# A change to a kernel

A Trainium2 kernel in raw Bass. Each change is traced through the code before it is run; then its result is given, and at the end why.

## The inputs

From the reference program:

~~~python
D_MODEL = 1024
BATCH = 1
SEQ = 512
DEPTH = 1
HEAD_DIM = 64
RWKV_HEADS = 16
RWKV_DIM = RWKV_HEADS * HEAD_DIM
DECAY_LORA = 64
AAA_LORA = 64
GATE_LORA = 160
GN_EPS = HEAD_DIM * 1e-5
RWKV_IN = 3 * RWKV_DIM + DECAY_LORA + AAA_LORA + GATE_LORA
DIL_GROUPS = ((128, 1), (512, 4), (2048, 16))
HEADS_PER_GROUP = 4
ATTN_HEADS = 3 * HEADS_PER_GROUP
ATTN_DIM = ATTN_HEADS * HEAD_DIM
ATTN_OUT_DIM = HEADS_PER_GROUP * HEAD_DIM
IN_SPLITS = (RWKV_DIM, RWKV_DIM, RWKV_DIM, DECAY_LORA, AAA_LORA, GATE_LORA,
             ATTN_DIM, ATTN_DIM, ATTN_DIM, D_MODEL, D_MODEL)
N_IN = RWKV_IN + 3 * ATTN_DIM + 2 * D_MODEL
MEM_LEN = 256
XATTN_HEADS = 4
XATTN_HEAD_DIM = D_MODEL // XATTN_HEADS
FFN_DIM = 4 * D_MODEL
NORM_EPS = 1e-6
DEPTH_2 = 2
F_WIDTH = D_MODEL
F_GROUP_DIM = 128
F_GROUPS = F_WIDTH // F_GROUP_DIM
RET_HEADS = 4
RET_DK = D_MODEL // RET_HEADS
RET_DV = D_MODEL // RET_HEADS
RET_QK = RET_HEADS * RET_DK
RET_V = RET_HEADS * RET_DV
CHUNK = 128
N_MOD = 6
def setup_inputs(seed=0):
    out = dict(first_inputs(seed))
    for name, value in second_inputs(seed + 1).items():
        if name != "x":
            out[name + "_2"] = value
    return out
def setup_inputs(seed=0):
    import zlib
    import numpy as np
    out = dict(_drawn_inputs(seed))
    spreads = {}
    factors = {'norm_mix_g': 3.945,
     'w2': 3.452,
     'a0': 4.133,
     'k_k': 5.35,
     'k_a': 3.173,
     'gn_w': 8.0,
     'gn_b': 8.0,
     'norm_x_g': 8.0,
     'norm_mem_g': 8.0,
     'norm_ffn_g': 3.089,
     'norm1_g_2': 7.319,
     'norm2_g_2': 6.045,
     'conv_b_2': 6.457,
     'final_g_2': 2.843}
    for name, (base, spread) in spreads.items():
        noise = np.random.default_rng([zlib.crc32(name.encode()), seed]).standard_normal(out[name].shape)
        drawn = base * np.exp(spread * noise) if base else spread * noise
        out[name] = __import__('jax').numpy.asarray(drawn.astype(out[name].dtype))
    for name, factor in factors.items():
        out[name] = (out[name] * factor).astype(out[name].dtype)
    return out
~~~

## The kernel

This version passes the check below. Parts that the changes do not touch are left out, as marked.

~~~python
import itertools
from contextlib import ExitStack
import numpy as np
import concourse.bass as bass
from concourse import mybir
P = 128
F32 = mybir.dt.float32
F32R = mybir.dt.float32r
ALU = mybir.AluOpType
ACT = mybir.ActivationFunctionType
AX_X = mybir.AxisListType.X
D = 1024
# ... lines 13 to 16 left out
CH = 64
NC = S // CH
# ... lines 19 to 38 left out
    at, out = 0, {}
# ... lines 40 to 49 left out
TABLE = [("ident", 128), ("ones", 128), ("heads", 128), ("centre", 128), ("strict", 64), ("incl", 64), ("level", 6 * 64),
# ... lines 51 to 62 left out
        self.tiles, self.stages, self.source, self.conv, self.splits, self.gates = [], {}, [], [], {}, {}
# ... lines 64 to 67 left out
    def plain(self, name, weight, layer, col, n, row=0, k=KT, src="A1"):
        start, per = len(self.tiles), UNIT // P
# ... lines 70 to 89 left out
        at = {}
# ... lines 91 to 100 left out
        def add(at, key, weight, col, src, order=range(KT)):
# ... lines 102 to 134 left out
            self.tiles[t]["bank"] = BANKS - 1
    def place(self):
        on, uses, nxt = {}, [0] * BANKS, 0
# ... lines 138 to 168 left out
        p.tiles[t]["bank"] = j % (BANKS - 1)
# ... lines 170 to 182 left out
        p.tiles[t]["bank"] = 3 * j
    for j, t in enumerate(range(*p.stages["x_q"])):
        p.tiles[t]["bank"] = (2, 1, 0, 3)[j % 4]
    p.split("n_ffn", "A1", 8, "x_q")
    before = "x_out"
# ... lines 188 to 191 left out
        before = f"down{c}"
# ... lines 193 to 206 left out
        before = f"ret_out{l}"
# ... lines 208 to 214 left out
def build_program(nc, plan, ap, out):
    tiles, stages, conv, splits = plan.tiles, plan.stages, plan.conv, plan.splits
# ... lines 217 to 230 left out
    with ctx:
# ... lines 232 to 234 left out
        def sem(name):
            if name not in sems:
                sems[name] = ctx.enter_context(nc.semaphore(name))
            return sems[name]
# ... lines 239 to 260 left out
        psum = ctx.enter_context(nc.psum_tensor("bank", [P, 8, 512], F32))
# ... lines 262 to 279 left out
        ident, ones, heads, centring, strict, incl, ident_c, reset, quads = (
            tab(n) for n in ("ident", "ones", "heads", "centre", "strict", "incl", "ident_c", "reset", "quads"))
# ... lines 282 to 295 left out
        AR0 = take(NC, 2, CH)
        GATES_AT = free_at[0]
        HC = NC // 2
        free_at[0] += 4 * S
        TRI, LAB, LAK = (take(HC, 2, CH) for _ in range(3))
        PX, TRIT = (take(NC, CH) for _ in range(2))
        AZ = take(NC, 2, CH)
        KT_, VT_, MRK = (take(HC, 2, CH) for _ in range(3))
        RBB = take(HC, 2 * 2, CH)
        TAZ = take(HC, 2, P)
# ... lines 306 to 312 left out
        AR1 = take(NC, 2, CH)
        MCX = take(NC, CH)
        take(NC * CH)
        BK, KK_, NP_, SC_ = (take(NC, CH) for _ in range(4))
        free_at[0] = 5 * KT * S // 4 + 3 * S
        YT, YSQ, BO1 = (take(S) for _ in range(3))
        arena = main_arena
        ARs, BOs = (AR0, AR1), (BO0, BO1)
# ... lines 321 to 356 left out
        def waves(n, rows=P):
# ... lines 358 to 425 left out
            return tiles[t]["bank"]
        def evacuated(eng, t):
            eng.wait_ge(sem(f"bank_free{bank_of(t)}"), tiles[t]["use"])
        def all_evacuated(eng, stage):
            for t in tiles[stages[stage][1] - 1]["on"].values():
# ... lines 431 to 483 left out
        STEPS = [("aB", "v"), ("bM", "v"), ("X0", "a"), ("P1", "v"), ("kM", "v"), ("D1", "v"), ("tV", "a"),
# ... lines 485 to 487 left out
                 ("scan", "v"), ("Y", "a")]
# ... lines 489 to 495 left out
        def emptied(eng, name, p):
            e, n = EMPTIED[name, p]
            eng.wait_ge(sem("rw_emptied_" + e), n)
        def made(eng, name, p):
            early = 1 if name == "aB" and p else 0
            late = 1 if name == "Y" and p + 1 < PAIRS else 0
# ... lines 502 to 504 left out
        def in_columns(name, p, w):
            return slot_of(name, p)[:, :, 0:4 * w].rearrange("p b (d s) -> p b d s", s=w)
        def by_token(x):
            return x.rearrange("p d h s -> p h d s")
        def by_head(x):
            return x.rearrange("p (d r) s -> p r d s", r=2)
        HALVES = slice(0, CH), slice(CH, P)
        def state(c):
            return SC_[:, c, :] if c > 1 else NP_[:, 0, :]
# ... lines 514 to 635 left out
        def _(pool):
            done = [0]
            def low_weights(end):
                for u in range(done[0], min(end, n_units)):
# ... lines 640 to 649 left out
                    for c in range(0, UNIT, UNIT // 4):
# ... lines 651 to 653 left out
                        ins = nc.gpsimd.tensor_tensor(w_lo[:, k, cols], weights_of(u)[:, cols], w_hi[:, k, cols].bitcast(F32),
# ... lines 655 to 658 left out
                done[0] = max(done[0], min(end, n_units))
# ... lines 660 to 677 left out
        def _(pe):
# ... lines 679 to 773 left out
            def sum_last(name, n=S):
# ... lines 775 to 778 left out
                for c in range(n // P):
                    cols = slice(c * P, (c + 1) * P)
                    nc.tensor.matmul(banks[5][:, c:c + 1], square_sum[:, cols], ones[:, 0:1], start=(c == 0), stop=False,
                                     skip_group_check=True)
                pe.wait_ge(sem("sq_ready"), s + 1)
                for c in range(n // P):
                    cols = slice(c * P, (c + 1) * P)
                    mm = nc.tensor.matmul(banks[5][:, c:c + 1], squares[:, s % 2, cols], ones[:, 0:1], start=False,
                                          stop=True, skip_group_check=True)
                mm.then_inc(sem("sq_used"), 1)
            def sum_half(name, h):
# ... lines 790 to 793 left out
                for c in chunks:
                    nc.tensor.matmul(o[:, c:c + 1], square_sum[:, c * P:(c + 1) * P], ones[:, 0:1],
                                     start=(c == chunks[0]), stop=False, skip_group_check=True)
                pe.wait_ge(sem("sq_ready"), s + 1)
                for c in chunks:
                    mm = nc.tensor.matmul(o[:, c:c + 1], squares[:, s % 2, c * P:(c + 1) * P], ones[:, 0:1],
                                          start=False, stop=True, skip_group_check=True)
                mm.then_inc(sem("sq_used"), 1)
            def sum_first_half(name):
                pe.wait_ge(sem("sq_used"), half_square(name, KT - 1, 0) + 1)
                pe.wait_ge(sem("stats_ready"), requests[0])
                for c in range(TC // 2):
                    mm = nc.tensor.matmul(half_bank(0)[:, c:c + 1], square_sum[:, c * P:(c + 1) * P], ones[:, 0:1],
                                          start=(c == 0), stop=True, skip_group_check=True)
                if name == "final":
                    pe.wait_ge(sem("scaled_sq_used"), FULL + TAIL)
                    for c in range(TC // 2):
                        mm = nc.tensor.matmul(half_bank(0)[:, TC + c:TC + c + 1], scaled_square_sum[:, c * P:(c + 1) * P],
                                              ones[:, 0:1], start=(c == 0), stop=True, skip_group_check=True)
                mm.then_inc(sem("first_half_summed"), 1)
            def sum_second_half(norm):
                sum_half(norm, 1)
                if norm == "final":
# ... lines 817 to 819 left out
                    for c in chunks:
                        nc.tensor.matmul(half_bank(1)[:, TC + c:TC + c + 1], scaled_square_sum[:, c * P:(c + 1) * P],
                                         ones[:, 0:1], start=(c == chunks[0]), stop=False, skip_group_check=True)
                    pe.wait_ge(sem("scaled_sq_ready"), s + 1)
                    for c in chunks:
                        mm = nc.tensor.matmul(half_bank(1)[:, TC + c:TC + c + 1], scaled_squares[:, s % 2, c * P:(c + 1) * P],
                                              ones[:, 0:1], start=False, stop=True, skip_group_check=True)
# ... lines 827 to 857 left out
            def opening_unscaled(name, split):
                t0 = stages[name][0]
                for k in range(KT):
                    for t in range(t0, t0 + 3):
                        tile(t, splits[split][0], only=k)
                    if k == 4:
                        pe.wait_ge(sem("sq_used"), squares_before("ffn") + KT)
                        pe.wait_ge(sem("stats_ready"), requests[0])
                        for c in range(TC):
                            mm = nc.tensor.matmul(banks[5][:, c:c + 1], square_sum[:, c * P:(c + 1) * P], ones[:, 0:1],
                                                  start=(c == 0), stop=True, skip_group_check=True)
# ... lines 869 to 871 left out
            def spread_residual():
                r = requests[0] - 2
                for c in range(TC):
                    mm = nc.tensor.transpose(banks[7][:, c * P:(c + 1) * P],
                                             rsqrt(r + c // 2)[:, c % 2:c % 2 + 1].to_broadcast([P, P]), ident)
                mm.then_inc(sem("residual_spread"), 1)
            def spread(bank, n=S, first=0):
# ... lines 879 to 881 left out
                for c in range(n // P):
                    mm = nc.tensor.transpose(bank[:, c * P:(c + 1) * P],
                                             rsqrt(r)[:, first + c:first + c + 1].to_broadcast([P, P]), ident)
# ... lines 885 to 901 left out
            def gated_stage(name, one, other, done=0):
                for t in range(stages[name][0] + done, stages[name][1]):
# ... lines 904 to 957 left out
            def turn(it):
                pe.wait_ge(sem("att_p"), it + 1)
                pe.wait_ge(sem("att_scored"), min(it + 2, 2 * TC))
                for b, at, w in turned_banks(it):
                    for n in range(at, at + w, P):
                        e, k = divmod(n, att_width(it))
                        mm = nc.tensor.transpose(banks[b][:, n - at:n - at + P], SCS[it % 2][:, e, k:k + P], ident)
                mm.then_inc(sem("att_t"), 1)
            def weigh(it):
                m, c = it // TC, it % TC
                pe.wait_ge(sem("att_turned"), it + 1)
                if c == 0:
                    all_evacuated(pe, f"v{m}")
                if it == TC:
                    pe.wait_ge(sem("tmp_ready"), splits["y_attn"][0] + 1)
                bl = att_blocks(it)
                for n, (g, kc) in enumerate(bl):
                    for e in range(2):
                        at, k = 384 * m + P * g + 64 * e, e * att_width(it) + n * P
                        mm = nc.tensor.matmul(banks[7][64 * e:64 * (e + 1), c * P:(c + 1) * P], VT[:, kc, at:at + 64],
                                              PT[:, k:k + P], start=(n == 0), stop=(n == len(bl) - 1))
                mm.then_inc(sem("att_y"), 1)
            def next_blocks(i, blocks):
                for k in blocks:
                    tile(stages["rkv1"][0] + i, splits["n_mix"][0], only=k)
            slot(0, 0)
            for it in range(2 * TC + 1):
                if it < 2 * TC:
                    scores(it)
                    if it:
                        slot(it, 0)
                else:
                    next_blocks(0, range(0, 2))
                if it:
                    turn(it - 1)
                if it < 2 * TC:
                    slot(it, 1)
                else:
                    next_blocks(0, range(2, 6))
                if it:
                    weigh(it - 1)
                if it < 2 * TC:
                    slot(it, 2)
            pe.wait_ge(sem("ld_masks"), 16)
            def start_group(name, p):
                n = STEP_NO[name, p] - 2
                if n >= 0:
                    emptied(pe, *STEP_AT[n])
                return slot_of(name, p)
            def to_tokens(name, p, lhs, rhs, w=CH):
                o = start_group(name, p)
                for d in range(NC // 2):
                    for h in range(2):
                        for r in range(2):
                            mm = nc.tensor.matmul(o[HALVES[r], h, w * d:w * (d + 1)], lhs(HALVES[h], 2 * d + r),
                                                  rhs(HALVES[h], 2 * d + r), start=True, stop=True)
                mm.then_inc(sem("rw_made"), 1)
            def to_heads(name, p, *terms, w=CH):
                o = start_group(name, p)
                for d in range(NC // 2):
                    for i, (lhs, rhs) in enumerate(terms):
                        for r in range(2):
                            for h in range(2):
                                mm = nc.tensor.matmul(o[HALVES[h], r, w * d:w * (d + 1)], lhs(HALVES[r], d, h),
                                                      rhs(HALVES[r], d, h), start=(i == 0), stop=(i == len(terms) - 1))
                mm.then_inc(sem("rw_made"), 1)
            def turned(name, p, src):
                o = start_group(name, p)
                for d in range(NC // 2):
                    mm = nc.tensor.transpose(o[:, 0, P * d:P * (d + 1)], src[:, P * d:P * (d + 1)], ident)
                mm.then_inc(sem("rw_made"), 1)
            def turned_a(p):
                o = start_group("tA", p)
                for c in range(NC):
                    for rows in HALVES:
                        mm = nc.tensor.matmul(o[rows, 0, CH * c:CH * (c + 1)], ARs[p % 2][rows, c, 0, :], ident_c[rows],
                                              start=True, stop=True)
                mm.then_inc(sem("rw_made"), 1)
            def next_rates(p):
                o = start_group("zz", p)
                pe.wait_ge(sem("lw_landed"), 16 * (p + 2))
                for h, rows in enumerate(HALVES):
                    mm = nc.tensor.matmul(o[:, h, :], LW_DA[rows, :], LORA[rows, :], start=True, stop=True)
                mm.then_inc(sem("rw_made"), 1)
# ... lines 1042 to 1061 stand in the diff
                return x.rearrange("p c s -> p (c s)")
            def flat_tokens(x):
                return x.rearrange("p d h s -> p (d h s)")
            def key_sums(b, p):
                pe.wait_ge(sem("rw_kk_sq"), p + 1)
                for c in range(TC):
                    for r, rows in enumerate(HALVES):
                        mm = nc.tensor.matmul(b[rows, 2 * c:2 * c + 2], RK[:, P * c + CH * r:P * c + CH * (r + 1)],
                                              heads[:, 0:P:CH], start=True, stop=True)
                return mm
            def side(name, p):
                if (name, p) not in SIDE_AT:
                    return
                b = banks[7]
                side_free(pe, name, p)
                if name == "zw":
                    pe.wait_ge(sem("lw_landed"), 16 * (p + 1))
                    mm = nc.tensor.matmul(b[:], LW_DA[0:64, :], LORA[0:64, :], start=True, stop=True)
                elif name == "za":
                    mm = nc.tensor.matmul(b[:], LW_DA[64:128, :], LORA[64:128, :], start=True, stop=True)
                elif name == "zg":
                    pe.wait_ge(sem("gate_weights_low"), p + 1)
                    nc.tensor.matmul(b[:], LW_G_HI[:, 0, :], GD_HI[:, 0, :], start=True, stop=False)
                    nc.tensor.matmul(b[:], LW_G_HI[:, 0, :], GD_LO, start=False, stop=False)
                    nc.tensor.matmul(b[:], LW_G_LO, GD_HI[:, 0, :], start=False, stop=False)
                    mm = nc.tensor.matmul(b[:], LW_G_HI[:, 1, :], GD_HI[:, 1, :], start=False, stop=True)
                elif name == "ks":
                    mm = key_sums(b, p)
                elif name == "kb":
                    requests[0] += 1
                    pe.wait_ge(sem("key_scales"), p + 1)
                    for d in range(NC // 2):
                        mm = nc.tensor.transpose(b[:, P * d:P * (d + 1)],
                                                 KEY_SCALES[:, 2 * d:2 * d + 2, :].rearrange("p r s -> p (r s)"), ident)
                    mm.then_inc(sem("spread"), 1)
                    return
                elif name == "bo":
                    pe.wait_ge(sem("rk_low"), p + 1)
                    nc.tensor.matmul(b[:], HEADS_R, RKH, start=True, stop=False)
                    mm = nc.tensor.matmul(b[:], HEADS_R, RKL, start=False, stop=True)
                else:
                    requests[0] += 1
                    pe.wait_ge(sem("spread"), requests[0])
                    for d in range(NC // 2):
                        mm = nc.tensor.transpose(b[:, P * d:P * (d + 1)], YT[:, P * d:P * (d + 1)], ident)
                mm.then_inc(sem("side_made"), 1)
            n_mix = splits["n_mix"][0]
            key_sums(banks[4], 0).then_inc(sem("first_sums"), 1)
            next_blocks(0, range(6, KT))
            pe.wait_ge(sem("lora_ready"), 1)
            pe.wait_ge(sem("tmp_ready"), splits["y_attn"][0] + 2)
            side("zw", 0)
            next_blocks(1, range(0, 2))
            side("za", 0)
            next_blocks(1, range(2, 5))
            side("kb", 0)
            next_blocks(1, range(5, KT))
            next_blocks(2, range(KT))
            filler = [t for p in range(PAIRS) for t in beside(p)]
            piece = [0]
            def pieces_until(end, inside=None):
                while piece[0] < min(end, KT * len(filler)):
                    tile(filler[piece[0] // KT], n_mix, only=piece[0] % KT, inside=inside)
                    piece[0] += 1
            def removals(p):
                pe.wait_ge(sem("rw_a"), p + 1)
                pe.wait_ge(sem("rw_b"), p + 1)
                to_tokens("aB", p, lambda rows, c: ARs[p % 2][rows, c, 0, :], lambda rows, c: BK[rows, c, :])
            for p in range(PAIRS):
                due = KT * sum(len(beside(q)) for q in range(p + 1))
                def pieces(n):
                    pieces_until(min(piece[0] + n, due + KT // 2))
                AR = ARs[p % 2]
                more = p + 1 < PAIRS
                def ahead_side(name):
                    if more:
                        side(name, p + 1)
                    else:
                        pieces(1)
                def of(x, a=None, b=None):
                    return lambda rows, d, h: x[rows, d, h, a:b]
                def left(rows, c):
                    return TRIT[rows, c, :]
                def solved(l):
                    turned(f"X{l}", p, flat_tokens(TRI))
                def below(l):
                    to_heads(f"P{l}", p, (of(LAB), of(TRI)))
                def raised(l):
                    emptied(pe, f"P{l}", p)
                    emptied(pe, f"X{l - 1}", p)
                    to_tokens(f"D{l}", p, left, lambda rows, c: PX[rows, c, :])
                def scan_step(b, c):
                    if c == 1:
                        emptied(pe, "N", p)
                    else:
                        pe.wait_ge(sem("rw_state"), p * (NC - 3) + c - 1)
                    for rows in HALVES:
                        mm = nc.tensor.matmul(b[rows, 0, CH * c:CH * (c + 1)], MCX[rows, c, :], state(c)[rows], start=True,
                                              stop=True)
                    mm.then_inc(sem("rw_made" if c == NC - 2 else "rw_stepped"), 1)
                if p == 0:
                    evacuated(pe, stages["rkv1"][0])
                    removals(0)
                pe.wait_ge(sem("rw_ar"), p + 1)
                to_tokens("bM", p, lambda rows, c: BK[rows, c, :], lambda rows, c: AR[rows, c, :, :], P)
                pieces(2)
                emptied(pe, "aB", p)
                solved(0)
                side("bo", p)
                pieces(1)
                emptied(pe, "aB", p)
                emptied(pe, "bM", p)
                below(1)
                pe.wait_ge(sem("rw_kx"), p + 1)
                to_tokens("kM", p, lambda rows, c: KK_[rows, c, :], lambda rows, c: AR[rows, c, :, :], P)
                raised(1)
                pieces(1)
                turned("tV", p, V)
                pieces(1)
                emptied(pe, "D1", p)
                below(2)
                pieces(1)
                emptied(pe, "D1", p)
                solved(1)
                if more:
                    next_rates(p)
                else:
                    pieces(1)
                raised(2)
                pieces(2)
                emptied(pe, "D2", p)
                solved(2)
                emptied(pe, "D2", p)
# ... lines 1195 to 1200 left out
                emptied(pe, "D3", p)
                below(4)
                emptied(pe, "D3", p)
# ... lines 1204 to 1207 left out
                emptied(pe, "kM", p)
                to_heads("Z", p, (of(LAK), of(VT_)))
                pieces(1)
                emptied(pe, "D4", p)
                solved(4)
                pieces(1)
                emptied(pe, "D4", p)
# ... lines 1215 to 1219 left out
                emptied(pe, "D5", p)
# ... lines 1221 to 1225 left out
                emptied(pe, "X5", p)
                emptied(pe, "tA", p)
                emptied(pe, "Z", p)
# ... lines 1229 to 1233 left out
                emptied(pe, "tK", p)
                emptied(pe, "tB", p)
                emptied(pe, "TAX", p)
                to_heads("N", p, (lambda rows, d, h: RBB[rows, d, 2 * h + 1, :], of(TAZ, CH, P)), (of(KT_), of(VT_)))
                emptied(pe, "tB", p)
                emptied(pe, "TAX", p)
                to_heads("RM", p, (of(TAZ, 0, CH), lambda rows, d, h: RBB[rows, d, 2 * h:2 * h + 2, :]), w=P)
# ... lines 1241 to 1254 left out
                y = start_group("Y", p)
                values_inside(y, p)
                emptied(pe, "RM", p)
                emptied(pe, "scan", p)
# ... lines 1259 to 1264 left out
            emptied(pe, "Y", PAIRS - 1)
# ... lines 1266 to 1301 left out
            for hd in range(XH):
# ... lines 1303 to 1308 left out
                for c in range(TC):
                    for n, (k, (a, b)) in enumerate(itertools.product(range(2), HI_LO)):
# ... lines 1311 to 1325 left out
                for m in range(2):
                    for c in range(TC):
                        mm = nc.tensor.transpose(banks[6 + m][:, c * P:(c + 1) * P], XP[:, c, m * P:(m + 1) * P], ident)
# ... lines 1329 to 1334 left out
                for d in range(2):
                    for n, (m, (a, b)) in enumerate(itertools.product(range(2), HI_LO)):
# ... lines 1337 to 1374 left out
            for l in range(LAYERS):
# ... lines 1376 to 1400 left out
                def fourier_tokens(p):
# ... lines 1402 to 1408 left out
                    nc.tensor.matmul(b[:, 0:HALF_WAVES], x[:, 0, :], COS_TOKEN[0], start=True, stop=False, skip_group_check=True)
                    nc.tensor.matmul(b[:, HALF_WAVES:S], x[:, 3, :], SIN_TOKEN, start=False, stop=False, skip_group_check=True)
                    nc.tensor.matmul(b[:, 0:HALF_WAVES], x[:, 1, :], COS_TOKEN[1], start=False, stop=False, skip_group_check=True)
                    nc.tensor.matmul(b, x[:, 2, :], LAST_AND_SIN, start=False, stop=True, skip_group_check=True).then_inc(
# ... lines 1413 to 1506 left out
            for c in range(TC // 2):
                mm = nc.tensor.transpose(banks[6][:, c * P:(c + 1) * P],
                                         rsqrt(len(REQUESTS) - 1)[:, c:c + 1].to_broadcast([P, P]), ident)
            mm.then_inc(sem("spread_again"), 1)
        @block.scalar
        def _(act):
            ahead = [0]
            counts = {}
            def done(ins, signal, wait=False):
                counts[signal] = counts.get(signal, 0) + 1
                ins.then_inc(sem(signal), 1)
                if wait:
                    act.wait_ge(sem(signal), counts[signal])
            def follow(t):
                T = tiles[t]
                again = T["rows"] and tiles[t + 1]["blocks"][0][0] == T["blocks"][0][0]
# ... lines 1523 to 1542 left out
            def take_tile(t, dst, n=S, func=ACT.Copy, scale=1.0, b0=0):
                if t not in NOW[0] and t not in NOW[1] and not tiles[t]["rows"]:
# ... lines 1545 to 1548 left out
            def take_high(t, dst, n=S, scale=1.0):
                if not tiles[t]["rows"]:
                    follow(t)
                tile_done(act, t)
                nc.scalar.activation(dst, banks[bank_of(t)][:, 0:n], ACT.Copy, scale=scale).then_inc(sem("xa_high"), 1)
# ... lines 1554 to 1574 left out
            def square(name, j, src, n=S):
# ... lines 1576 to 1578 left out
                nc.scalar.activation(squares[:, s % 2, 0:n], src, ACT.Square).then_inc(sem("sq_ready"), 1)
            def scaled_square(j, s, cols):
                if s >= 2:
                    act.wait_ge(sem("scaled_sq_used"), s - 1)
                nc.scalar.activation(scaled_squares[:, s % 2, cols], H[:, j, cols], ACT.Square,
                                     scale=prm("g_final", j)).then_inc(sem("scaled_sq_ready"), 1)
            def square_half(name, j, h):
# ... lines 1586 to 1591 left out
                nc.scalar.activation(squares[:, s % 2, half_cols(h)], H[:, j, half_cols(h)], ACT.Square).then_inc(
# ... lines 1593 to 1625 left out
            done(nc.scalar.activation(squares[:, 1, 0:8], tmp[:, 0, 0:8], ACT.Identity), "table_loaded", wait=True)
            act.wait_ge(sem("ld_gain"), 16)
            for j in range(KT):
# ... lines 1629 to 1631 left out
                done(nc.scalar.activation(acts["A2"][:, 0, j, :], H[:, j, :], ACT.Identity, scale=prm("g_mix", j)), "x_high")
# ... lines 1633 to 1667 left out
                        if tiles[t]["rows"]:
# ... lines 1669 to 1676 left out
            def turned_out(it):
# ... lines 1678 to 1682 left out
                done(ins, "att_turned")
            def key_squares(p):
                act.wait_ge(sem("shift_done"), 3 + 3 * p + 2)
                done(nc.scalar.activation(RK, K, ACT.Square, scale=prm("k_k", p)), "rw_kk_sq")
            for it in range(2 * TC):
# ... lines 1688 to 1694 left out
                done(ins, "att_exp")
# ... lines 1696 to 1701 left out
            done(nc.scalar.activation(LORA[0:64, :], LORA[0:64, :], ACT.Tanh), "lora_ready")
            key_squares(0)
            turned_out(2 * TC - 1)
            for i in range(2):
                done(nc.scalar.activation(GD[:, i, :], GD[:, i, :], ACT.Sigmoid), "lora_ready")
            def raw(p, i):
                to_raw(stages[f"rkv{p}"][0] + i, 3 + 3 * p + i)
            def decay_sums(p):
                done(nc.scalar.activation(SW, SW, ACT.Copy, bias=0.5, scale=0.5), "rw_sw")
# ... lines 1711 to 1714 left out
            def key_scales(p):
# ... lines 1716 to 1719 left out
                done(nc.scalar.copy(KEY_SCALES, rsqrt(r).unsqueeze(2).to_broadcast([P, 8, CH])), "key_scales")
            def decays(p, i):
                act.wait_ge(sem("rw_cs"), p + 1)
                dst, src, sign = ((W, CS, 1), (WI, CS, -1), (WX, WX, 1))[i]
                done(nc.scalar.activation(dst, src, ACT.Exp, scale=sign * LOG_DECAY), "rw_w")
            def high_products(p):
                act.wait_ge(sem("rw_rk"), p + 1)
                done(nc.scalar.copy(RKH, RK), "rk_high")
            def high_gate_weights(p):
                act.wait_ge(sem("lw_g_landed"), 16 * (p + 1))
                done(nc.scalar.copy(LW_G_HI, LW_G), "lw_g_high")
# ... lines 1731 to 1737 left out
            done(nc.scalar.copy(GD_HI, GD), "gate_inputs_high")
# ... lines 1739 to 1745 left out
            done(nc.scalar.copy(HEADS_R, heads), "heads_rounded", wait=True)
            high_products(0)
            for p in range(PAIRS):
                more = p + 1 < PAIRS
                if more:
                    if p:
                        made(act, "zz", p - 1)
                    else:
                        side_made(act, "za", 0)
                    act.dma_start(LW_DA, ap["lora_w"][p + 1, :, 0, :]).then_inc(sem("lw_landed"), 16)
                def copied(name, dst, src):
                    made(act, name, p)
                    nc.scalar.activation(dst, src, ACT.Copy).then_inc(sem("rw_emptied_a"), 1)
                def stored(q):
                    act.wait_ge(sem("y_out"), q + 1)
                    act.dma_start(y_scratch[q], YO[:, q % 2, :]).then_inc(sem(f"y_stored{q % 2}"), 16)
                def one_bank(name):
                    return slot_of(name, p)[:, 0, :]
                def turned(name, x):
                    copied(name, x.rearrange("p d h s -> p (d h s)"), one_bank(name))
                def solved(l):
                    copied(f"X{l}", TRIT.rearrange("p c s -> p (c s)"), one_bank(f"X{l}"))
                def next_rates():
                    made(act, "zz", p)
                    z = slot_of("zz", p)
                    nc.scalar.activation(SW, z[:, 0, :], ACT.Tanh, bias=half_bias[:, p + 1:p + 2], scale=0.5)
                    nc.scalar.activation(A_, z[:, 1, :], ACT.Tanh, bias=half_bias[:, 9 + p:10 + p],
                                         scale=0.5).then_inc(sem("rw_emptied_a"), 1)
                    emptied(act, "zz", p)
                    decay_sums(p + 1)
                nxt = beside(p)
                gates = [] if p + 2 < PAIRS else list(enumerate(nxt, 4 * (p + 2 - PAIRS)))
                def gate(i):
                    j, t = gates[i]
                    take_tile(t, GATES[:, j, :], func=ACT.Sigmoid)
                solved(0)
                turned("tV", VT_)
                solved(1)
                if more:
                    next_rates()
                if p:
                    high_gate_weights(p - 1)
                if more:
                    raw(p + 1, 2)
                solved(2)
                if p >= 2:
                    stored(p - 2)
                follow(nxt[0])
                turned("tK", KT_)
                follow(nxt[1])
                solved(3)
                if more:
                    decays(p + 1, 0)
                copied("Z", by_head(AZ[:, :, 1, :]), in_columns("Z", p, CH))
                if more:
                    decays(p + 1, 1)
                solved(4)
                if more:
                    key_squares(p + 1)
                copied("tA", AZ[:, :, 0, :], one_bank("tA").rearrange("p (c s) -> p c s", s=CH))
                if more:
                    decays(p + 1, 2)
                copied("tB", RBB.rearrange("p d i s -> p (d i) s")[:, 1:16:2, :],
                       one_bank("tB").rearrange("p (c s) -> p c s", s=CH))
                solved(5)
                if p:
                    side_made(act, "zg", p - 1)
                    nc.scalar.copy(GATE, banks[7][:]).then_inc(sem("side_emptied"), 1)
                if more:
                    key_scales(p + 1)
                copied("TAX", by_token(TAZ), in_columns("TAX", p, P))
                if not gates:
                    raw(p + 2, 0)
                if p:
                    act.wait_ge(sem("gate_weights_low"), p)
                    act.dma_start(LW_G, ap["lora_w"][p, :, 1:3, :]).then_inc(sem("lw_g_landed"), 16)
                if gates:
                    follow(nxt[3])
                    gate(0)
                    gate(1)
# ... lines 1826 to 1834 stand in the diff
                if not gates:
                    raw(p + 2, 1)
                follow(nxt[2])
            stored(PAIRS - 2)
            high_gate_weights(PAIRS - 1)
            act.wait_ge(sem("y_stored0"), 16 * PAIRS // 2)
            act.wait_ge(sem("y_stored1"), 16 * (PAIRS // 2 - 1))
            act.dma_start(YB[:, 0:PAIRS - 1, :], y_scratch.rearrange("j p t -> p j t")).then_inc(sem("ld_y"), 16)
            for t in range(*stages["attn_out"]):
                follow(t)
            q = splits["y_rwkv"][0]
            for j, t in enumerate(range(*stages["gate_r"])):
                evacuated(act, stages["attn_out"][0] + j)
                take_tile(t, GATES[:, j, :], func=ACT.Sigmoid)
                high(q + j)
            act.dma_start(MEM, ap["mem"]).then_inc(sem("ld_mem"), 16)
            act.dma_start(H, ap["x"]).then_inc(sem("ld_x"), 16)
            def gates(t_gates, behind=lambda j: None):
                for j, t in enumerate(t_gates):
                    i = counts.get("gate_ready", 0)
                    behind(j - 2)
                    if i >= 2:
                        act.wait_ge(sem("gate_used"), i - 1)
                    follow(t)
                    tile_done(act, t)
                    nc.scalar.activation(gate_buf[:, i % 2, :], banks[bank_of(t)][:], ACT.Sigmoid).then_inc(
                        sem(f"bank_free{bank_of(t)}"), 1)
                    counts["gate_ready"] = i + 1
                    follow(t + 1)
            q = splits["merged"][0]
            for j, t in enumerate(range(*stages["rwkv_out"])):
                follow(t)
                if j:
                    high(q + j - 1)
            high(q + KT - 1)
            act.wait_ge(sem("ld_mem"), 16)
            q = splits["n_mem"][0]
            for i, t in enumerate(range(*stages["mix_out"])):
                follow(t)
                for j in range(2 * (i % 4), 2 * (i % 4) + 2):
                    if i < 4:
                        square("mem", j, MEM[:, j, :], M)
                    else:
                        high(q + j)
            for j, t in enumerate(range(*stages["mem_k"])):
                for i in range(2 * j, min(2 * j + 2, KT)):
                    evacuated(act, stages["mix_out"][0] + i)
                    square("x", i, H[:, i, :])
                take_high(t, KM_HI[:, j, :], M)
            q = splits["n_x"][0]
            def take_memory(t):
                T = tiles[t]
                take_high(t, VM_HI[:, T["token"], T["col"]:T["col"] + T["width"]], T["width"])
            t0, t1 = stages["mem_v"]
            cast_to(tiles[t0]["blocks"][-1][0])
            for j in range(KT // 2):
                if j >= 2:
                    cast_to(VALUE_UNITS[j + 2])
                high(q + j)
            take_together((t0, t0 + 1), take_memory, 3)
            cast_to(VALUE_UNITS[7] + 1)
            for j in range(KT // 2, KT):
                if j == 6:
                    cast_to(VALUE_UNITS[7] + 2)
                high(q + j)
            take_together((t0 + 2, t0 + 3), take_memory, 3)
            def x_query(j):
                take_high(stages["x_q"][0] + j, XQ_HI[:, j % 4, :], scale=1.0 / 16)
            follow(stages["x_q"][0] + 1)
            x_query(0)
            x_query(1)
            for hd in range(XH):
                for c in range(TC):
                    act.wait_ge(sem("x_max"), TC * hd + c - c % 2 + 2)
                    done(nc.scalar.activation(XP[:, c, :], banks[4 + c // 2][:, M * (c % 2):M * (c % 2 + 1)], ACT.Exp,
                                              bias=x_stat[:, c, 0:1], scale=1.0, accum_out=x_stat[:, c, 1:2]), "x_scored")
                if hd + 1 < XH:
                    x_query(2 * hd + 2)
                else:
                    cast_opening("x_out", 4)
# ... lines 1915 to 1917 left out
                for m in range(2):
                    done(nc.scalar.copy(XPT_HI[:, m, :], banks[6 + m][:]), "x_turned")
# ... lines 1920 to 1925 left out
            done(nc.scalar.activation(c_act, prm("c", 0, ADA_CHUNKS), ACT.Silu), "c_ready")
# ... lines 1927 to 1935 left out
            for c, _ in enumerate(chunks_of(FF1)):
                q = splits[f"hidden{c}"][0]
                t0, t1 = stages[f"up{c}"]
                for t in range(t0, t1):
# ... lines 1940 to 1943 left out
                    nc.scalar.activation(tmp[:, (q + t - t0) % 2, :], RELU[:, i % 2, :], ACT.Square).then_inc(
# ... lines 1945 to 1951 left out
            for l in range(LAYERS):
# ... lines 1953 to 1976 left out
                def take_features(p):
# ... lines 1978 to 1981 left out
                    done(nc.scalar.copy(PF[:, p % 2, 2:4, :], banks[5][:, 0:2 * P].rearrange("p (b f) -> p b f", f=P)), "f_sines")
# ... lines 1983 to 2019 left out
                done(nc.scalar.copy(NYQUIST_W, nyquist_raw), "f_rows_rounded")
# ... lines 2021 to 2032 left out
                for i in (0, 2):
                    done(nc.scalar.copy(NYQUIST[32 * i:32 * i + KT, 0:HALF_WAVES], banks[4][0:KT, 0:HALF_WAVES]), "f_rows_high")
                for j in range(KT):
                    follow(FOURIER_TILES[KT * l + j])
                    tile_done(act, FOURIER_TILES[KT * l + j])
                    done(nc.scalar.copy(UF[:, j % 2, 1:S // 2], banks[5 + j % 2][:, 1:S // 2]), "odd_copied")
# ... lines 2039 to 2042 left out
                def take_values(hd):
# ... lines 2044 to 2047 left out
                    for t in range(t0, t0 + TC):
# ... lines 2049 to 2051 left out
                        for i, values in enumerate((RV, RV_NEXT)):
                            src, shift = banks[bank_of(t)][:, 256 * i:256 * (i + 1)], ret_shift[:, TC * i + c:TC * i + c + 1]
                            done(nc.scalar.activation(values[:, c, :], src, ACT.Copy, scale=-1.0 / 256, accum_out=shift),
# ... lines 2055 to 2058 left out
                    done(nc.scalar.copy(RV_HI, RV), "ret_high")
                def take_next_values(hd):
                    act.wait_ge(sem("ret_y"), 2 * (XH * l + hd))
                    done(nc.scalar.copy(RV_HI, RV_NEXT), "ret_high")
                def rotated_high(hd, i, dst, src):
                    act.wait_ge(sem("rotated"), 2 * (XH * l + hd) + i + 1)
                    done(nc.scalar.copy(dst, src), "ret_high")
                for hd in range(XH):
# ... lines 2067 to 2090 left out
                    for i in range(2):
                        act.wait_ge(sem("ret_masked"), TC * n + 2 * i + 2)
                        done(nc.scalar.copy(RP_HI[:, i], RP[:, 2 * i:2 * i + 2, :]), "ret_high")
                    follow(ahead_tiles[1])
                    for d in range(2):
                        act.wait_ge(sem("ret_y"), 2 * n + d + 1)
                        done(nc.scalar.activation(ROT[:, 2 + d, :], banks[6 + d][:], ACT.Square), "ret_sq")
                    for d in range(2):
                        done(nc.scalar.copy(RY[:, d, :], banks[6 + d][:]), "ret_copied")
# ... lines 2100 to 2119 left out
                for c, (a, n) in enumerate(chunks_of(FF2)):
                    t0 = stages[f"ff_in{l}_{c}"][0]
                    q = splits[f"ff{l}_{c}"][0]
                    for j in range(n):
# ... lines 2124 to 2129 left out
                        done(nc.scalar.activation(CONV[:, i % 2, 0, :], CONV[:, i % 2, 0, :], ACT.Gelu), "gelu")
# ... lines 2131 to 2144 left out
            for j in range(POOL_FROM, KT):
                x = H[:, j, half_cols(1)]
                done(nc.scalar.activation(x, x, ACT.Identity, scale=prm("g_out", j)), "y_gained")
# ... lines 2148 to 2154 left out
        def _(dve):
# ... lines 2156 to 2164 left out
                do(make_op(banks[bank_of(t)]), f"bank_free{bank_of(t)}", tiles[t]["use"])
# ... lines 2166 to 2252 left out
            def add_half(name, j, h, scale):
# ... lines 2254 to 2259 left out
                ins = (V_.tensor_tensor(x, x, y, ALU.add) if scale is None else
                       V_.scalar_tensor_tensor(x, y, scale, x, ALU.mult, ALU.add))
                do(ins, *((f"bank_free{bank_of(t)}", tiles[t]["use"]) if h else ("half_taken", half_tile(name, j) + 1)))
# ... lines 2263 to 2451 left out
            def decayed_a(p):
                dve.wait_ge(sem("rw_w"), 3 * p + 3)
                do(V_.scalar_tensor_tensor(ARs[p % 2][:, :, 0, :], by_chunk(K), -1.0, by_chunk(WX), ALU.mult, ALU.mult), "rw_a")
# ... lines 2455 to 2457 left out
            def decayed_r(p):
                dve.wait_ge(sem("rw_w"), 3 * p + 1)
                do(V_.tensor_tensor(ARs[p % 2][:, :, 1, :], by_chunk(R), by_chunk(W), ALU.mult), "rw_ar")
# ... lines 2461 to 2483 left out
            def square_sums(p):
                dve.wait_ge(sem("rw_ysq"), p + 1)
                do(V_.tensor_reduce(norm_sums, YSQ.rearrange("p (g s) -> p g s", s=CH), AX_X, ALU.add))
            def centre_values(p):
                emptied(dve, "tV", p)
                v = VT_.rearrange("p d h s -> p (d h) s")
# ... lines 2490 to 2494 left out
            def normalise(p):
                r = counts["stats_ready"]
                dve.wait_ge(sem("inverse_ready"), r)
                y = YT.rearrange("p (g s) -> p g s", s=CH)
                emptied(dve, "Y", p)
# ... lines 2500 to 2528 left out
            for p in range(PAIRS):
                AR = ARs[p % 2]
                more = p + 1 < PAIRS
                def strictly(name, dst):
                    made(dve, name, p)
                    do(V_.tensor_tensor(by_token(dst), in_columns(name, p, P)[:, :, :, 0:CH], mask(strict), ALU.mult))
                def inclusive(name, dst):
                    do(V_.tensor_tensor(by_token(dst), in_columns(name, p, P)[:, :, :, CH:P], mask(incl), ALU.mult),
                       "rw_emptied_v")
                triangle = by_token(TRI)
                def below(l):
                    made(dve, f"P{l}", p)
                    do(V_.tensor_tensor(by_head(PX), in_columns(f"P{l}", p, CH), mask(level[:, l, :]), ALU.mult),
                       "rw_emptied_v")
                def raised(l):
                    made(dve, f"D{l}", p)
                    do(V_.tensor_tensor(triangle, triangle, in_columns(f"D{l}", p, CH), ALU.add), "rw_emptied_v")
                w_end = w_ends[:, p % 2, :]
                rm = in_columns("RM", p, P)
# ... lines 2548 to 2550 left out
                def scanned(c):
                    last = c == NC - 2
                    if last:
                        made(dve, "scan", p)
                    else:
                        dve.wait_ge(sem("rw_stepped"), p * (NC - 3) + c)
                    do(V_.scalar_tensor_tensor(state(c + 1), slot_of("scan", p)[:, 0, CH * c:CH * (c + 1)],
# ... lines 2558 to 2560 left out
                do(V_.tensor_tensor(triangle, in_columns("aB", p, CH), mask(level[:, 0, :]), ALU.mult))
# ... lines 2562 to 2566 left out
                inclusive("bM", RBB[:, :, 0:4:2, :])
# ... lines 2568 to 2573 left out
                inclusive("kM", MRK)
# ... lines 2575 to 2620 left out
                do(V_.tensor_tensor(by_head(NP_), in_columns("N", p, CH),
# ... lines 2622 to 2653 left out
            scale_back(PAIRS - 1, YSQ)
            attention_out(3, KT)
            dve.wait_ge(sem("ld_y"), 16)
            for j in range(PAIRS):
                if j < PAIRS - 1:
                    do(V_.tensor_copy(tmp[:, (q + j) % 2, :], YB[:, j, :]), "tmp_ready")
                else:
                    finish(PAIRS - 1, YSQ)
# ... lines 2662 to 2928 left out
                       f"bank_free{bank_of(t)}", tiles[t]["use"])
# ... lines 2930 to 3028 left out
def constant_arrays():
# ... lines 3030 to 3033 left out
    same = head[:, None] == head[None, :]
    tables["ident"] = np.eye(P)
# ... lines 3036 to 3168 left out
~~~

## The check

Each version is built for the chip and then run in the instruction-level simulator with its race detector on. The run must end, and the outputs must be finite and agree with the reference within bounds. A version can fail by a data race, a semaphore race, a deadlock, NaN or inf, wrong values, a read of memory that it has not written, or a refusal by the build. The simulator fills memory that was never written with NaN and refuses most reads of bytes that still belong to an earlier tile.

## Change 1, to the kernel above

~~~diff
--- before.py
+++ after.py
@@ -1042,20 +1042,21 @@
             def values_inside(o, p):
                 for d in range(NC // 2):
                     for h in range(2):
-                        for rows in HALVES:
-                            nc.tensor.matmul(o[rows, h, CH * d:CH * (d + 1)], RBB[rows, d, 2 * h, :], TAZ[rows, d, h, CH:P],
-                                             start=d == 0, stop=False, skip_group_check=True)
                         for r, rows in enumerate(HALVES):
-                            mm = nc.tensor.matmul(o[rows, h, CH * d:CH * (d + 1)], MRK[rows, d, h, :], VT_[rows, d, h, :],
-                                                  start=False, stop=2 * d + r == 0, skip_group_check=True)
+                            nc.tensor.matmul(o[HALVES[r ^ h], h, CH * d:CH * (d + 1)], RBB[rows, d, 2 * h, :],
+                                             TAZ[rows, d, h, CH:P], start=d == 0, stop=False, skip_group_check=True)
+                    for h in range(2):
+                        for r, rows in enumerate(HALVES):
+                            mm = nc.tensor.matmul(o[HALVES[r ^ h], h, CH * d:CH * (d + 1)], MRK[rows, d, h, :],
+                                                  VT_[rows, d, h, :], start=False, stop=2 * d + r == 0, skip_group_check=True)
                 mm.then_inc(sem("rw_inside"), 1)
             def values_of_states(o, p):
                 for d in range(NC // 2):
                     for h, from_rows in enumerate(HALVES):
-                        for r, rows in enumerate(HALVES):
+                        for r in range(2):
                             c = 2 * d + r
                             if c:
-                                mm = nc.tensor.matmul(o[rows, h, CH * d:CH * (d + 1)], ARs[p % 2][from_rows, c, 1, :],
+                                mm = nc.tensor.matmul(o[HALVES[r ^ h], h, CH * d:CH * (d + 1)], ARs[p % 2][from_rows, c, 1, :],
                                                       state(c)[from_rows], start=False, stop=True, skip_group_check=True)
                 mm.then_inc(sem("rw_made"), 1)
             def flat(x):
@@ -1826,9 +1827,12 @@
                 if more:
                     high_products(p + 1)
                 made(act, "Y", p)
-                done(nc.scalar.activation(by_token(YSQ.rearrange("p (d h s) -> p d h s", h=2, s=CH)), in_columns("Y", p, CH),
-                                          ACT.Square), "rw_ysq")
-                copied("Y", by_token(YT.rearrange("p (d h s) -> p d h s", h=2, s=CH)), in_columns("Y", p, CH))
+                y, o = YT.rearrange("p (d h s) -> p d h s", h=2, s=CH), in_columns("Y", p, CH)
+                nc.scalar.activation(y[:, :, 0, :], o[:, 0], ACT.Copy)
+                nc.scalar.activation(y[HALVES[0], :, 1, :], o[HALVES[1], 1], ACT.Copy)
+                nc.scalar.activation(y[HALVES[1], :, 1, :], o[HALVES[0], 1], ACT.Copy).then_inc(sem("rw_emptied_a"), 1)
+                emptied(act, "Y", p)
+                done(nc.scalar.activation(YSQ, YT, ACT.Square), "rw_ysq")
                 if gates:
                     gate(2)
                     gate(3)
~~~

### Trace

1. The diff, hunk by hunk.
- Hunk 1a, `values_inside`: the output rows become `HALVES[r ^ h]`; the `h` loop is split, so all four RBB·TAZ matmuls of a `d` precede the four MRK·VT_ ones. Touches slot "Y" in PSUM (`o[:, h, ...]`), `rw_inside`.
- Hunk 1b, `values_of_states`: the output rows become `HALVES[r ^ h]`. Touches slot "Y", `rw_made`.
- Hunk 2, ScalarE: one Square out of PSUM plus `copied("Y", ...)` become three copies into YT, `emptied(act, "Y", p)`, and a Square from YT into YSQ. Touches YT, YSQ, `rw_emptied_a`, `rw_ysq`.

2. Shapes. `CH = 64`, S = 512, so NC = 8 and `d` runs 0..3. `psum` is `[P, 8, 512]` fp32, and `next_rates` writes `o[:, h, :]` from `LORA[rows, :]`, so index `h` of a slot is a bank of 512 columns. Y uses columns 0..255 of two banks, called Y0 and Y1 here. The body of `slot_of` is left out.

3. Placement. For h = 0, `r ^ 0 = r`: unchanged. For h = 1, chunk parity r = 0 lands on partitions 64..127 and r = 1 on 0..63. All three terms use the same `r ^ h`: d = 2, h = 1, r = 0 (chunk 4) writes Y1, partitions 64..127, columns 128..191 in the RBB, the MRK and the state matmul. Outputs of 64 rows start at 0 or 64, legal column-tile starts. The terms agree.

4. Written-bits. `start=d == 0` fires on four matmuls: (Y0, 0..63), (Y0, 64..127), (Y1, 64..127), (Y1, 0..63). The Trainium skill, PSUM — Partial Sum Buffer, states that a start clears the bits of the whole bank on the quadrants written, and that later matmuls overwrite where clear and add where set. Each bank half gets exactly one start, ahead of every other write there.
- d = 0: MRK adds onto columns 0..63.
- d = 1 and d = 3: RBB finds columns 64..127 and 192..255 clear, overwrites; MRK adds.
- State terms add for c = 1..7. The skipped c = 0 is now (Y0, 0..63) and (Y1, 64..127), the same places that carry `stop=2 * d + r == 0`.
Sums come out as before.

5. Do two row tiles write one bank and quadrant at once? The same page says that unordered TensorE writes from different row tiles of one tiling mode into one bank and quadrant collide. The row tile follows the operands' start partition.
- `values_inside`: operands start at `rows`. Row tile 0 writes (Y0, 0..63) and (Y1, 64..127); row tile 64 writes (Y0, 64..127) and (Y1, 0..63). Each bank half has a single row tile inside this function.
- `values_of_states`: operands start at `from_rows = HALVES[h]`. Row tile 0 writes only Y0, row tile 64 only Y1.
- Across the two: (Y0, 64..127) and (Y1, 64..127) change row tile. Before the change these were (Y0, 64..127) and (Y1, 0..63). The count is two in both versions.

6. The boundary between the functions. The last four matmuls of `values_inside` (d = 3) go to (Y0, low, tile 0), (Y0, high, tile 64), (Y1, high, tile 0), (Y1, low, tile 64), and the last carries `rw_inside`. The first state matmul (d = 0, h = 0, r = 1) writes (Y0, high) from tile 0; the next writes (Y1, high or low) from tile 64. Between them stand `emptied(pe, "RM", p)` and `emptied(pe, "scan", p)`; lines 1259 to 1264, with the call and any wait on `rw_inside`, are left out. `rw_inside` still rides on the final matmul of the function, once per pair, and the Trainium skill, TensorE: Matmul & The Clock Gate, states that matmuls complete in program order, so that increment covers all 32 matmuls in the new order, including the (Y1, high) writes.

7. `rw_made`. In `values_of_states` the last matmul is d = 3, h = 1, r = 1, c = 7, one increment as before. `made(act, "Y", p)` is kept in front of the first copy; the `made` inside the removed `copied` was a repeat of it. No wait is lost.

8. The copies. `y` is `[128, 4, 2, 64]` as (d, h, s); `o` is `[128, 2, 4, 64]` as (bank, d, s).
- Copy 1: `y[:, :, 0, :]` from `o[:, 0]`, `[128, 4, 64]` both sides.
- Copy 2: `y[0:64, :, 1, :]` from `o[64:128, 1]`, which holds r = 0. Right half.
- Copy 3: `y[64:128, :, 1, :]` from `o[0:64, 1]`, which holds r = 1. Right half.
The three destinations are disjoint and together fill all of YT in the old layout. All PSUM read was written in step 4.

9. Legality of the shifted copy. Input in PSUM starts at partition 64 and output in SBUF at 0, and the reverse, 64 channels each, fp32 on both sides. An engine operand carries its own start address with one channel count per instruction, and both starts are quadrant boundaries. The equal-start check NCC_IBIR297 concerns two SBUF inputs on VectorE, and these copies have one input. On a ScalarE partition shift as such the Trainium skill does not say more; this stays the open point.

10. `rw_emptied_a`. One increment for Y per pair before, one after, at the same position in the sequence behind "TAX". The `EMPTIED` numbers hold. The increment sits on copy 3; ScalarE's queue is strict FIFO, and the kernel's `next_rates` has the same form, with SW consumed after `emptied(act, "zz", p)`. Every PSUM read of Y precedes the increment, so PE's reuse through `start_group` is covered, now with one reader fewer on the banks.

11. Square of YT. The same-engine read after write is closed by `emptied(act, "Y", p)`, a wait on ScalarE's own increment just issued, so it cannot block. YSQ and YT share the flat layout (d h s), the one the old Square wrote. Values are the squares of the same fp32 numbers.

12. Can YT be overwritten while the Square reads it? This is new: `emptied(Y)` now fires before ScalarE has finished with YT. `normalise(p)` takes `y = YT...`, and waits `inverse_ready` at `r = counts["stats_ready"]` before `emptied(dve, "Y", p)`. `square_sums(p)` waits `rw_ysq >= p + 1` before reducing YSQ into `norm_sums`, which the normalisation needs. On VectorE the sums of pair p come ahead of the scaling of pair p by that data flow, so the `rw_ysq` wait precedes the write. The calls themselves and `scale_back`, `finish` are left out.

13. Writes of YT and YSQ against earlier readers. The YT write moves ahead by one instruction, and no wait stood between the old Square and the old copy except the repeated `made`. Copy 1 therefore has the same waits behind it, among them `side_made(act, "zg", p - 1)`. The YSQ write moves later. Closed by the unchanged waits.

14. Deadlock. `rw_ysq` now follows `rw_emptied_a` instead of leading it; both come from ScalarE with no foreign wait between them, so no cycle forms. For the last pair, `emptied(pe, "Y", PAIRS - 1)` is met by copy 3.

15. Weighing. No fault follows from the printed lines. Possible ones, in order of meeting: a build refusal of the shifted ScalarE copy (step 9), a PSUM row-tile conflict at the function boundary (step 6), a VectorE write of YT against the Square (step 12). The riskiest new access is the Square's read of YT, closed by `emptied(act, "Y", p)` before it and `dve.wait_ge(sem("rw_ysq"), p + 1)` after it. The version is expected to pass.

Verdict before the run: it passes the check (chance of passing: 80 in 100).

### Result

The version passed the check. It also gave the right result on a Trainium2 chip.

## Why change 1 passed

A near version failed with a data race:

~~~text
PsumBankConflict: PSUM bank conflict (core 0): PE WRITE(bank) and the earlier PE WRITE(bank) both use PSUM bank 3, partitions 64-95, and nothing orders them: the earlier instruction is PE instruction #1428 and engine PE is only synchronized with PE instructions through #1421. PSUM collision: two Tensor Engine matmuls from different row tiles (stationary operands at SBUF partitions 64 and 0, tiling mode 64x64) write the same PSUM bank quadrant (partitions 64-127 and 64-127) without ordering. The PE array runs different row tiles of one tiling mode concurrently; on trn2 this is NRT error 1004 (PSUM_COLLISION) at 4 or more fp32 columns per matmul and silently wrong sums at 1-2 columns.
[cut]
~~~

From that version to this one (the hunks that bear on the fault; 3 others are left out):

~~~diff
--- before.py
+++ after.py
@@ -1041,12 +1041,12 @@
                 mm.then_inc(sem("rw_made"), 1)
             def values_inside(o, p):
-                for d0, h in itertools.product(range(0, NC // 2, 2), range(2)):
-                    for d in (d0, d0 + 1):
+                for d in range(NC // 2):
+                    for h in range(2):
                         for r, rows in enumerate(HALVES):
-                            nc.tensor.matmul(o[HALVES[r ^ d % 2], h, CH * d:CH * (d + 1)], RBB[rows, d, 2 * h, :],
+                            nc.tensor.matmul(o[HALVES[r ^ h], h, CH * d:CH * (d + 1)], RBB[rows, d, 2 * h, :],
                                              TAZ[rows, d, h, CH:P], start=d == 0, stop=False, skip_group_check=True)
-                    for d in (d0, d0 + 1):
+                    for h in range(2):
                         for r, rows in enumerate(HALVES):
-                            mm = nc.tensor.matmul(o[HALVES[r ^ d % 2], h, CH * d:CH * (d + 1)], MRK[rows, d, h, :],
+                            mm = nc.tensor.matmul(o[HALVES[r ^ h], h, CH * d:CH * (d + 1)], MRK[rows, d, h, :],
                                                   VT_[rows, d, h, :], start=False, stop=2 * d + r == 0, skip_group_check=True)
                 mm.then_inc(sem("rw_inside"), 1)
~~~

The weakest place is the choice of output half. The rule is in the Trainium skill, PSUM — Partial Sum Buffer, and in the message alike: unordered TensorE writes from different row tiles of one tiling mode into one bank and quadrant collide. The row tile follows the operands' `rows`.

`o[HALVES[r ^ h], h, ...]` keeps it. Bank `h` is fixed per output, so each bank half is written by one row tile for all four `d` of `values_inside`. The original `o[rows, h, ...]` held by the same property.

The near version wrote `HALVES[r ^ d % 2]`, where `%` binds first. With d = 0, r = 1, operands at partition 64 write partitions 64-127; the next matmul, d = 1, r = 0, writes that half of the same bank from operands at partition 0, with no wait between. That fits the message's "partitions 64 and 0" on "64-127 and 64-127", and is likely the pair #1428 belongs to; the message names no function. It also left the halves with `start=d == 0` written at d = 1 by the other tile.

In the passing version two bank halves still change row tile between `values_inside` and `values_of_states`. What orders them is not printed; likely a wait on `rw_inside`. The shifted ScalarE copies built and gave right values on the chip.

The trace in hindsight. Step 5 decided it: one row tile per bank half inside `values_inside`, the property the near version lost. No step that the verdict rests on proves false. Step 10's "one reader fewer on the banks" holds per bank half only: the ScalarE instructions that read Y in PSUM rise from two to three.

Step 6 rested on left-out lines for the boundary between the two functions, and step 12 on the unprinted calls of `square_sums` and `normalise`; step 2 inferred the two banks without the body of `slot_of`. The race detector raised neither the boundary nor the Square's read of YT, which settles both for the check. Step 9's doubt is settled by the build and the chip run: ScalarE copies 64 partitions from PSUM start 64 to SBUF start 0, and the reverse.

To carry over. When a change remaps the PSUM output partitions of 64-row matmuls, list for each bank half the operand start partition of every matmul that writes it between two waits or explicit drains that cover the earlier matmuls. Two different starts in one list, in one tiling mode, are a collision, whatever the columns.
